# A change to a kernel

A Trainium2 kernel in Tile. Each change is traced through the code before it is run; then its result is given, and at the end why.

## The inputs

From the reference program:

~~~python
D_MODEL = 1024
BATCH = 1
SEQ = 512
DEPTH = 2
GRID_W = 64
Q_BLOCK = 128
ROPE_THETA = 10000.0
EPS = 1e-6
GQA_HEADS = 8
GQA_KV_HEADS = 2
GQA_GROUP = GQA_HEADS // GQA_KV_HEADS
GQA_HEAD_DIM = 64
GQA_WIDTH = GQA_HEADS * GQA_HEAD_DIM
GQA_KV_WIDTH = GQA_KV_HEADS * GQA_HEAD_DIM
MLA_HEADS = 8
MLA_Q_RANK = 256
MLA_KV_RANK = 128
MLA_NOPE_DIM = 64
MLA_ROPE_DIM = 32
MLA_V_DIM = 64
MLA_QK_DIM = MLA_NOPE_DIM + MLA_ROPE_DIM
MLA_WIDTH = MLA_HEADS * MLA_V_DIM
MIX_WIDTH = GQA_WIDTH + MLA_WIDTH
IN_SIZES = (GQA_WIDTH, GQA_KV_WIDTH, GQA_KV_WIDTH, MLA_Q_RANK, MLA_KV_RANK + MLA_ROPE_DIM)
IN_WIDTH = sum(IN_SIZES)
IN_OFFSETS = tuple(int(v) for v in np.cumsum(IN_SIZES)[:-1])
MEM_TOKENS = 256
MEM_HEADS = 4
MEM_HEAD_DIM = 128
MEM_WIDTH = MEM_HEADS * MEM_HEAD_DIM
N_EXPERTS = 16
EXPERT_FF = 512
EC_CAPACITY_FACTOR = 2
kernel_name = "hybrid_gqa_mla_memxattn_ecmoe_encoder"
_drawn_inputs = setup_inputs
def setup_inputs(seed: int = 0) -> dict:
    key = jax.random.key(seed)
    ks = iter(jax.random.split(key, 32))
    L = DEPTH
    def w(shape, fan_in):
        return jax.random.normal(next(ks), shape, jnp.float32) * fan_in ** -0.5
    def gain(shape):
        return 1.0 + 0.02 * jax.random.normal(next(ks), shape, jnp.float32)
    return {
        "x": jax.random.normal(next(ks), (BATCH, SEQ, D_MODEL), jnp.float32),
        "mem": jax.random.normal(next(ks), (BATCH, MEM_TOKENS, D_MODEL), jnp.float32),
        "ln_mix": gain((L, D_MODEL)),
        "w_in": w((L, D_MODEL, IN_WIDTH), D_MODEL),
        "gqa_q_norm": gain((L, GQA_HEAD_DIM)),
        "gqa_k_norm": gain((L, GQA_HEAD_DIM)),
        "mla_q_norm": gain((L, MLA_Q_RANK)),
        "mla_kv_norm": gain((L, MLA_KV_RANK)),
        "w_q_b": w((L, MLA_Q_RANK, MLA_HEADS * MLA_QK_DIM), MLA_Q_RANK),
        "w_kv_b": w((L, MLA_KV_RANK, MLA_HEADS * (MLA_NOPE_DIM + MLA_V_DIM)), MLA_KV_RANK),
        "out_norm_gqa": gain((L, GQA_WIDTH)),
        "out_norm_mla": gain((L, MLA_WIDTH)),
        "w_o": w((L, MIX_WIDTH, D_MODEL), MIX_WIDTH),
        "ln_mem": gain((L, D_MODEL)),
        "ln_mem_kv": gain((L, D_MODEL)),
        "w_mem_q": w((L, D_MODEL, MEM_WIDTH), D_MODEL),
        "w_mem_kv": w((L, D_MODEL, 2 * MEM_WIDTH), D_MODEL),
        "w_mem_o": w((L, MEM_WIDTH, D_MODEL), MEM_WIDTH),
        "ln_ffn": gain((L, D_MODEL)),
        "w_router": w((L, D_MODEL, N_EXPERTS), D_MODEL),
        "w_gate": w((L, N_EXPERTS, D_MODEL, EXPERT_FF), D_MODEL),
        "w_up": w((L, N_EXPERTS, D_MODEL, EXPERT_FF), D_MODEL),
        "w_down": w((L, N_EXPERTS, EXPERT_FF, D_MODEL), EXPERT_FF),
        "ln_final": gain((D_MODEL,)),
    }
def setup_inputs(seed=0):
    import zlib
    import numpy as np
    out = dict(_drawn_inputs(seed))
    spreads = {}
    factors = {'gqa_q_norm': 4.102,
     'gqa_k_norm': 3.811,
     'mla_q_norm': 3.646,
     'out_norm_gqa': 3.047,
     'out_norm_mla': 3.247,
     'ln_mem': 8.0,
     'ln_mem_kv': 8.0,
     'ln_ffn': 3.802,
     'ln_final': 2.922}
    for name, (base, spread) in spreads.items():
        noise = np.random.default_rng([zlib.crc32(name.encode()), seed]).standard_normal(out[name].shape)
        drawn = base * np.exp(spread * noise) if base else spread * noise
        out[name] = __import__('jax').numpy.asarray(drawn.astype(out[name].dtype))
    for name, factor in factors.items():
        out[name] = (out[name] * factor).astype(out[name].dtype)
    return out
~~~

## The kernel

This version passes the check below. Parts that the changes do not touch are left out, as marked.

~~~python
from contextlib import ExitStack
import numpy as np
import concourse.bass as bass
import concourse.tile as tile
from concourse import mybir
from concourse._compat import with_exitstack
F32 = mybir.dt.float32
F32R = mybir.dt.float32r
AF = mybir.ActivationFunctionType
ALU = mybir.AluOpType
AX = mybir.AxisListType
PSUM = bass.MemoryType.PSUM
P = 128
D = 1024
S = 512
L = 2
NB = S // P
ND = D // P
EPS = 1e-6
NE = 16
CAP = 64
FF = 512
EW_KEEP = 2
EW_A = 20
EW_B = 8
P_BUFS = 5
B4 = 12
LA = 4
@with_exitstack
def kernel_body(ctx: ExitStack, tc: tile.TileContext, a: dict, out: bass.AP):
    nc = tc.nc
    const = ctx.enter_context(tc.tile_pool(name="const", bufs=1))
    ew = ctx.enter_context(tc.tile_pool(name="ew", bufs=EW_KEEP))
    ps = ctx.enter_context(tc.tile_pool(name="ps", bufs=8, space=PSUM))
    uid = [0]
    def nm(s):
        uid[0] += 1
        return f"{s}_{uid[0]}"
    def bank():
        return ps.tile([P, 512], F32, tag="ps", name=nm("ps"))
    x = const.tile([P, NB, D], F32, name="x")
    ident = const.tile([P, P], F32, name="ident")
    nc.sync.dma_start(ident, a["ident"])
    gains = const.tile([P, L, 43], F32, name="gains")
# ... lines 45 to 47 left out
    mhalf = const.tile([P, 16], F32, name="mhalf")
    nc.gpsimd.memset(mhalf, -0.5)
    ones = const.tile([P, 1], F32, name="ones")
    nc.gpsimd.memset(ones, 1.0)
    qkg = const.tile([P, L, 128], F32, name="qkg")
    rope_m = const.tile([P, 2, NB, 32], F32, name="rope_m")
    wr = const.tile([P, L, ND, NE], F32, name="wr")
    iota = const.tile([P, CAP], F32, name="iota")
    ident_r = const.tile([P, P], F32R, name="ident_r")
    def late_constants():
        nc.sync.dma_start(qkg, a["qkg"])
        nc.sync.dma_start(rope_m, a["rope_m"])
        nc.sync.dma_start(wr, a["wr"])
        nc.sync.dma_start(iota, a["iota"])
        nc.vector.tensor_copy(ident_r, ident)
    G_MIX, G_MEM, G_MKV, G_FFN, G_CQ, G_CKV, G_OG, G_OM = 0, 8, 16, 24, 32, 34, 35, 39
    def gain(l, base, i):
        return gains[:, l, base + i:base + i + 1]
    def rstd(pool, ss, n, width, tag="rs", eps=EPS):
        v = pool.tile([P, n], F32, tag=tag + "v", name=nm("var"), bufs=2)
        nc.vector.tensor_scalar(v, ss, 1.0 / width, eps, op0=ALU.mult, op1=ALU.add)
        r = pool.tile([P, n], F32, tag=tag, name=nm("rstd"), bufs=2)
        nc.gpsimd.tensor_tensor(out=r, in0=v, in1=mhalf[:, :n], op=ALU.pow)
        return r
    def split(dst_hi, dst_lo, src, scale=1.0):
        if isinstance(scale, float) and scale == 1.0:
            nc.scalar.copy(dst_hi, src)
            nc.vector.tensor_tensor(out=dst_lo, in0=src, in1=dst_hi.bitcast(F32), op=ALU.subtract)
        else:
            nc.scalar.activation(dst_hi, src, AF.Copy, scale=scale)
            nc.vector.scalar_tensor_tensor(out=dst_lo, in0=src, scalar=scale, in1=dst_hi.bitcast(F32),
                                           op0=ALU.mult, op1=ALU.subtract)
    class Weights:
        def __init__(self, pool, chunks):
            self.pool, self.chunks, self.made, self.i = pool, chunks, [], 0
        def make(self, ahead):
            while len(self.made) < min(self.i + ahead, len(self.chunks)):
                src, nk, n = self.chunks[len(self.made)]
                raw = self.pool.tile([P, 2, 512], F32, tag="raw", name=nm("raw"), bufs=3)
                hi = self.pool.tile([P, 2, 512], F32R, tag="whi", name=nm("whi"), bufs=2)
                lo = self.pool.tile([P, 2, 512], F32R, tag="wlo", name=nm("wlo"), bufs=2)
                nc.sync.dma_start(raw[:, :nk, :n], src)
                split(hi[:, :nk, :n], lo[:, :nk, :n], raw[:, :nk, :n])
                self.made.append((hi, lo))
        def get(self):
            self.make(2)
            self.i += 1
            return self.made[self.i - 1]
    def mm3(o, lh, ll, rh, rl, start, stop):
        nc.tensor.matmul(o, lh, rh, start=start, stop=False)
        nc.tensor.matmul(o, ll, rh, start=False, stop=False)
        nc.tensor.matmul(o, lh, rl, start=False, stop=stop)
    def square_sum(ss, src, n, scale=1.0):
        j = const.tile([P, 512], mybir.dt.bfloat16, tag="junk", name=nm("junk"), bufs=1)
        nc.scalar.activation(j[:, :n], src, AF.Square, scale=scale, accum_out=ss)
    class Norm:
        def __init__(self, src):
            self.src = src
            self.ss = const.tile([P, NB, 2], F32, tag="nss", name=nm("nss"), bufs=3)
            self.v = const.tile([P, NB], F32, tag="nv", name=nm("nv"), bufs=3)
            self.r = const.tile([P, NB], F32, tag="nr", name=nm("nr"), bufs=3)
        def half(self, b, n):
            square_sum(self.ss[:, b, n:n + 1], self.src(b)[:, n * 512:(n + 1) * 512], 512)
        def rstd(self, b):
            ss, v = self.ss[:, b, :], self.v[:, b:b + 1]
            nc.vector.tensor_scalar(v, ss[:, 0:1], 1.0 / D, EPS, op0=ALU.mult, op1=ALU.add)
            nc.vector.scalar_tensor_tensor(out=v, in0=ss[:, 1:2], scalar=1.0 / D, in1=v, op0=ALU.mult, op1=ALU.add)
            nc.gpsimd.tensor_tensor(out=self.r[:, b:b + 1], in0=v, in1=mhalf[:, :1], op=ALU.pow)
            return self.r[:, b:b + 1]
        def apply(self, b, dst):
            nc.vector.tensor_scalar(dst, self.src(b), self.rstd(b), None, op0=ALU.mult)
    def x_norm():
        return Norm(lambda b: x[:, b, :])
    def softmax_exp(pool, s, n, groups=1, scale=None):
        m = pool.tile([P, groups], F32, tag="smm", name=nm("smm"), bufs=6)
        nc.vector.tensor_reduce(out=m, in_=s.rearrange("p (g n) -> p g n", g=groups), axis=AX.X, op=ALU.max, negate=True)
        if scale is not None:
            nc.vector.tensor_scalar(m, m, scale, None, op0=ALU.mult)
        p = pool.tile([P, 512], F32, tag="P", name=nm("P"), bufs=P_BUFS)
        z = pool.tile([P, groups], F32, tag="smz", name=nm("smz"), bufs=6)
        for g in range(groups):
            nc.scalar.activation(p[:, g * n:(g + 1) * n], s[:, g * n:(g + 1) * n], AF.Exp,
                                 bias=m[:, g:g + 1], scale=1.0 if scale is None else scale,
                                 accum_out=z[:, g:g + 1])
        return p, z
    def softmax_div(pool, p, z, n, groups=1):
        rz = pool.tile([P, groups], F32, tag="smr", name=nm("smr"), bufs=6)
        nc.vector.reciprocal(out=rz, in_=z)
        for g in range(groups):
            pg = p[:, g * n:(g + 1) * n]
            nc.vector.tensor_scalar(pg, pg, rz[:, g:g + 1], None, op0=ALU.mult)
    ks2 = [[2 * i, 2 * i + 1] for i in range(4)]
    for l in range(L):
        core_s, mix_s = ExitStack(), ExitStack()
        cp = core_s.enter_context(tc.tile_pool(name=f"core{l}", bufs=1, reuse_waits="tile"))
        ap = mix_s.enter_context(tc.tile_pool(name=f"mix{l}", bufs=1, reuse_waits="tile"))
        def b4(shape, dt, n):
            return cp.tile(shape, dt, tag="b4", name=nm(n), bufs=B4)
        chunks = []
        for w, n in (("w_in_a", 384), ("w_in_b", 384), ("w_in_c", 416)):
            chunks += [(a[w][l, i], 2, n) for i in range(4)]
        chunks += [(a["w_q_b"][l, g], 2, 384) for g in range(2)]
        for g in range(2):
            chunks += [(a["w_o"][l, g, n, i], 2, 512) for n in range(2) for i in range(2)]
        for w in ("w_mem_k", "w_mem_v", "w_mem_q"):
            chunks += [(a[w][l, i], 2, 512) for i in range(4)]
        chunks += [(a["w_mem_o"][l, n, i], 2, 512) for n in range(2) for i in range(2)]
        W = Weights(cp, chunks)
        def gemm_tok(his, los, ks, n, mid=(), post=()):
            acc = [bank() for _ in range(NB)]
            nk = sum(len(k) for k in ks)
            for ci, kk in enumerate(ks):
                if ci in mid:
                    mid[ci]()
                wh, wl = W.get()
                for b in range(NB):
                    bs = slice(b * P, (b + 1) * P)
                    for j, k in enumerate(kk):
                        mm3(acc[b][:, :n], his[k][:, bs], los[k][:, bs], wh[:, j, :n], wl[:, j, :n], k == 0, k == nk - 1)
                if ci in post:
                    post[ci]()
            return acc
        def transposed(xn, nblk, base, kper):
            his, los = [], []
            for d in range(ND):
                if d % kper == 0:
                    th = b4([P, kper, nblk * P], F32R, "hTh")
                    tl = b4([P, kper, nblk * P], F32R, "hTl")
                pt = bank()
                for b in range(nblk):
                    nc.tensor.transpose(pt[:, b * P:(b + 1) * P], xn(b)[:, d * P:(d + 1) * P], ident)
                split(th[:, d % kper, :], tl[:, d % kper, :], pt[:, :nblk * P], gain(l, base, d))
                his.append(th[:, d % kper, :])
                los.append(tl[:, d % kper, :])
            return his, los
        def x_transposed(base):
            return transposed(lambda b: x[:, b, :], NB, base, 2)
        W.make(1)
        if l == 0:
            nc.sync.dma_start(x[:, :, 512:1024], xd[:, :, 512:1024])
        W.make(2)
        his, los = x_transposed(G_MIX)
        mix_norm, ev = x_norm(), ap.tile([P, NB], F32, tag="ev", name=nm("ev"))
        def mix_rstd():
            for b in range(NB):
                for n in range(2):
                    mix_norm.half(b, n)
                mix_norm.rstd(b)
            nc.vector.tensor_scalar(ev, mix_norm.v, EPS, None, op0=ALU.mult)
        tabs = {}
        def rope_tables():
            if l == 0:
                late_constants()
            rope_g = ap.tile([P, 2, NB, 64], F32, tag="rope", name=nm("rope_g"))
            nc.sync.dma_start(rope_g, a["rope_g"])
            for nme, goff, sc in (("q", 0, 0.125), ("k", 64, 1.0)):
                g1 = ap.tile([P, 64], F32, tag="g1" + nme, name=nm("g1"))
                nc.gpsimd.tensor_scalar(g1, qkg[:, l, goff:goff + 64], sc, None, op0=ALU.mult)
                tcos = ap.tile([P, NB, 64], F32, tag="tc" + nme, name=nm("tc"))
                tsin = ap.tile([P, NB, 64], F32, tag="ts" + nme, name=nm("ts"))
                nc.gpsimd.tensor_tensor(out=tcos, in0=rope_g[:, 0], in1=g1.unsqueeze(1).broadcast_to([P, NB, 64]),
                                        op=ALU.mult)
                for hf in range(2):
                    o = slice(hf * 32, hf * 32 + 32)
                    i = slice(32 - hf * 32, 64 - hf * 32)
                    nc.gpsimd.tensor_tensor(out=tsin[:, :, o], in0=rope_g[:, 1, :, o],
                                            in1=g1[:, i].unsqueeze(1).broadcast_to([P, NB, 32]), op=ALU.mult)
                tabs[nme] = (tcos, tsin)
        qk = ap.tile([P, NB, 768], F32, tag="u12", name=nm("qk"))
        vg = ap.tile([P, NB, 128], F32, tag="vg", name=nm("vg"))
        cq = ap.tile([P, NB, 416], F32, tag="cq", name=nm("cq"))
        def rope_heads(pt, b, dst, nh, tab):
            w = nh * 64
            j = ap.tile([P, 384], F32, tag="rsq", name=nm("rsq"))
            nc.scalar.square(j[:, :w], pt)
            ss = ap.tile([P, 8], F32, tag="rss", name=nm("rss"), bufs=2)
            nc.vector.tensor_reduce(out=ss[:, :nh], in_=j[:, :w].rearrange("p (h d) -> p h d", d=64), axis=AX.X,
                                    op=ALU.add)
            r = rstd(ap, ss[:, :nh], nh, 64, tag=f"rr{nh}", eps=ev[:, b:b + 1])
            tcos, tsin = tab
            pv = pt.rearrange("p (h d) -> p h d", d=64)
            t1 = ap.tile([P, 384], F32, tag="rt1", name=nm("rt1"), bufs=2)
            t1v = t1[:, :w].rearrange("p (h d) -> p h d", d=64)
            nc.vector.tensor_tensor(out=t1v, in0=pv, in1=tcos[:, b:b + 1, :].broadcast_to([P, nh, 64]), op=ALU.mult)
            t2 = ap.tile([P, 384], F32, tag="rt2", name=nm("rt2"), bufs=2)
            t2v = t2[:, :w].rearrange("p (h d) -> p h d", d=64)
            for hf in range(2):
                o = slice(hf * 32, hf * 32 + 32)
                i = slice(32 - hf * 32, 64 - hf * 32)
                nc.vector.tensor_tensor(out=t2v[:, :, o], in0=pv[:, :, i],
                                        in1=tsin[:, b:b + 1, o].broadcast_to([P, nh, 32]), op=ALU.mult)
            nc.gpsimd.tensor_tensor(out=t1[:, :w], in0=t1[:, :w], in1=t2[:, :w], op=ALU.add)
            for d in dst:
                nc.vector.tensor_tensor(out=d, in0=t1v, in1=r.unsqueeze(2).broadcast_to([P, nh, 64]), op=ALU.mult)
        def q_cols(b, h0, nh):
            return [qk[:, b, h0 * 64:(h0 + nh) * 64].rearrange("p (h d) -> p h d", d=64)]
        acc_a = gemm_tok(his, los, ks2, 384, post={0: lambda: (rope_tables(), mix_rstd())})
        acc_b = gemm_tok(his, los, ks2, 384, post={
            b: lambda b=b: rope_heads(acc_a[b][:, 0:384], b, q_cols(b, 0, 6), 6, tabs["q"]) for b in range(NB)})
        def evac_b(b):
            kc = qk[:, b, 512:768].rearrange("p (h r d) -> p h r d", h=2, r=2)
            rope_heads(acc_b[b][:, 128:256], b, [kc[:, :, r, :] for r in range(2)], 2, tabs["k"])
            rope_heads(acc_b[b][:, 0:128], b, q_cols(b, 6, 2), 2, tabs["q"])
            nc.scalar.activation(vg[:, b, :], acc_b[b][:, 256:384], AF.Copy, scale=mix_norm.r[:, b:b + 1])
        class Unit:
            pass
        def stage_a(u):
            u.p, u.z = softmax_exp(cp, u.pair.score(u.r, u.qb), S)
        def stage_a2(u):
            softmax_div(cp, u.p, u.z, S)
        def stage_b(u):
            if u.w % 4 == 0:
                u.pair.pt = [b4([P, NB, 256], F32, "PT") for _ in range(2)]
            u.pt = u.pair.pt
            pt = bank()
            for tb in range(NB):
                nc.tensor.transpose(pt[:, tb * P:(tb + 1) * P], u.p[:, tb * P:(tb + 1) * P], ident)
            qs = slice(u.qb % 2 * P, u.qb % 2 * P + P)
            nc.scalar.copy(u.pt[u.r][:, :, qs], pt.rearrange("p (t q) -> p t q", t=NB))
        def stage_c(u):
            if u.w % 4 != 3:
# ... lines 269 to 273 left out
            for tb in range(NB):
                for r in range(2):
                    nc.tensor.matmul(o[r * 64:r * 64 + 64, qs], u.pair.v(r, tb), u.pt[r][:, tb, :],
                                     start=tb == 0, stop=tb == NB - 1)
            if u.w == 7:
                u.pair.grp.add(o)
        class Group:
            def __init__(self, gbase, norm=None):
                self.gbase, self.norm, self.h, self.l, self.sq = gbase, norm, [], [], None
            def add(self, o):
                t = b4([P, 2, S], F32R, "oT")
                split(t[:, 0, :], t[:, 1, :], o, gain(l, self.gbase, len(self.h)))
                self.h.append(t[:, 0, :])
                self.l.append(t[:, 1, :])
                s2 = ap.tile([P, S], F32, tag="osq", name=nm("osq"), bufs=2)
                nc.scalar.square(s2, o)
                if self.sq is None:
                    self.sq = s2
                else:
                    nc.gpsimd.tensor_tensor(out=self.sq, in0=self.sq, in1=s2, op=ALU.add)
            def block(self, n, b):
                if b == 0:
                    self.w = [W.get() for _ in range(2)]
                acc = bank()
                bs = slice(b * P, (b + 1) * P)
                for k in range(4):
                    wh, wl = self.w[k // 2]
                    mm3(acc, self.h[k][:, bs], self.l[k][:, bs], wh[:, k % 2, :], wl[:, k % 2, :], k == 0, k == 3)
                if n == 0 and b == 0:
                    pss = bank()
# ... lines 304 to 307 left out
                xs = x[:, b, n * 512:(n + 1) * 512]
                nc.vector.scalar_tensor_tensor(out=xs, in0=acc, scalar=self.r[:, b:b + 1], in1=xs,
                                               op0=ALU.mult, op1=ALU.add)
                if self.norm is not None:
                    self.norm.half(b, n)
            def pieces(self):
                return [lambda n=n, b=b: self.block(n, b) for n in range(2) for b in range(NB)]
        class Pair:
            pass
# ... lines 317 to 321 left out
        def prep_kk():
            kk = ap.tile([P, 2, 2, S], F32R, tag="k8", name=nm("kk"), bufs=2)
            st["kk"] = kk
            for h in range(2):
                pk = bank()
                for b in range(NB):
                    nc.tensor.transpose(pk[:, b * P:(b + 1) * P], qk[:, b, 512 + h * P:512 + h * P + P], ident)
                split(kk[:, h, 0, :], kk[:, h, 1, :], pk)
        def prep_q(hp):
            pq = bank()
            for b in range(NB):
                nc.tensor.transpose(pq[:, b * P:(b + 1) * P], qk[:, b, hp * P:(hp + 1) * P], ident)
            t = ap.tile([P, 2, S], F32R, tag="qm4", name=nm("qs"), bufs=4)
            for r in range(2):
                split(t[r * 64:r * 64 + 64, r, :], t[64 - r * 64:128 - r * 64, r, :], pq[r * 64:r * 64 + 64, :])
            st["q", hp] = t
        def pair_g(hp):
            pr = Pair()
            t, kk, kvh = st["q", hp], st["kk"], hp // 2
            def score(r, qb):
                s = bank()
                for i in range(2):
                    nc.tensor.matmul(s, t[:, r, qb * P:(qb + 1) * P], kk[:, kvh, i, :], start=i == 0, stop=i == 1)
                return s
            pr.score, pr.v, pr.grp = score, (lambda r, tb: vg[:, tb, kvh * 64:kvh * 64 + 64]), grp_g
            return pr
        def kr_rows():
            km = ap.tile([P, 2, 2, S], F32R, tag="k8", name=nm("km"), bufs=2)
            pt = bank()
            for b in range(NB):
                nc.tensor.transpose(pt[:96, b * P:(b + 1) * P], cq[:, b, 320:416], ident)
            for i in range(2):
                split(km[64:96, i, 0, :], km[64:96, i, 1, :], pt[64:96, :])
            st.setdefault("km", []).append(km)
        def mla_t():
            st["cqh"], st["cql"] = [], []
            for d in range(2):
                pt = bank()
                for b in range(NB):
                    nc.tensor.transpose(pt[:, b * P:(b + 1) * P], cq[:, b, d * P:(d + 1) * P], ident)
                t = b4([P, 2, S], F32R, "cqT")
                split(t[:, 0, :], t[:, 1, :], pt, gain(l, G_CQ, d))
                st["cqh"].append(t[:, 0, :])
                st["cql"].append(t[:, 1, :])
            ckvT = b4([P, 2, S], F32R, "ckvT")
            pt = bank()
            for b in range(NB):
                nc.tensor.transpose(pt[:, b * P:(b + 1) * P], cq[:, b, 256:384], ident)
            split(ckvT[:, 0, :], ckvT[:, 1, :], pt, gain(l, G_CKV, 0))
            st["ckvT"] = ckvT
        def mla_q(g, b):
            if g == 0 and b == 0:
                st["qm"] = ap.tile([P, NB, 8, 96], F32, tag="u12", name=nm("qm"))
# ... lines 375 to 377 left out
            wh, wl = st["wq"]
            acc = bank()
            bs = slice(b * P, (b + 1) * P)
            for k in range(2):
                mm3(acc[:, :384], st["cqh"][k][:, bs], st["cql"][k][:, bs], wh[:, k, :384], wl[:, k, :384], k == 0, k == 1)
            av = acc[:, 0:384].rearrange("p (h d) -> p h d", d=96)
            dst = qm[:, b, g * 4:g * 4 + 4, :]
            rq = st["rq"][:, b:b + 1]
            nc.scalar.activation(dst[:, :, 0:64], av[:, :, 0:64], AF.Copy, scale=rq)
            t1 = ap.tile([P, 4, 32], F32, tag="mt1", name=nm("mt1"), bufs=2)
            t2 = ap.tile([P, 4, 32], F32, tag="mt2", name=nm("mt2"), bufs=2)
# ... lines 389 to 394 left out
        def mla_kv_load():
            st["kvraw"] = b4([P, 2, 512], F32, "kvraw")
            nc.sync.dma_start(st["kvraw"], a["w_kv_b"][l])
        def mla_kv():
            wkh = b4([P, 2, 512], F32R, "wk")
            wvh = b4([P, 2, 512], F32R, "wv")
            raw = st["kvraw"]
            split(wkh[:, 0, :], wkh[:, 1, :], raw[:, 0, :])
            split(wvh[:, 0, :], wvh[:, 1, :], raw[:, 1, :])
            st["wkh"], st["wvh"] = wkh, wvh
            st["vm"] = ap.tile([P, NB, 512], F32, tag="vm", name=nm("vm"))
        def mla_v(b):
            acc = bank()
            bs = slice(b * P, (b + 1) * P)
            ckvT, wvh, vm = st["ckvT"], st["wvh"], st["vm"]
            mm3(acc, ckvT[:, 0, bs], ckvT[:, 1, bs], wvh[:, 0, :], wvh[:, 1, :], True, True)
            nc.scalar.copy(vm[:, b, :], acc)
        def prep_mk(hp):
            km, wkh, ckvT = st["km"][hp % 2], st["wkh"], st["ckvT"]
            pk = bank()
            hs = slice(hp * P, hp * P + P)
            mm3(pk, wkh[:, 0, hs], wkh[:, 1, hs], ckvT[:, 0, :], ckvT[:, 1, :], True, True)
            for i in range(2):
                split(km[0:64, i, 0, :], km[0:64, i, 1, :], pk[i * 64:i * 64 + 64, :])
        def prep_mq(h):
            qm = st["qm"]
            pq = bank()
            for b in range(NB):
                nc.tensor.transpose(pq[:96, b * P:(b + 1) * P], qm[:, b, h, :], ident)
            t = ap.tile([P, 2, S], F32R, tag="qm4", name=nm("qmT"), bufs=4)
            split(t[:96, 0, :], t[:96, 1, :], pq[:96, :], msc)
            st["qm", h] = t
        def pair_m(hp):
            pr = Pair()
            ts = [st["qm", 2 * hp + r] for r in range(2)]
            km, vm = st["km"][hp % 2], st["vm"]
            def score(r, qb):
                s = bank()
                bs = slice(qb * P, (qb + 1) * P)
                mm3(s, ts[r][:96, 0, bs], ts[r][:96, 1, bs], km[:96, r, 0, :], km[:96, r, 1, :], True, True)
                return s
            pr.score, pr.grp = score, grp_m
            pr.v = lambda r, tb: vm[:, tb, (2 * hp + r) * 64:(2 * hp + r) * 64 + 64]
            return pr
        hooks = {}
        def at(i, f):
            hooks.setdefault(i, []).append(f)
        at(0, prep_kk)
        for hp in range(4):
            at(max(0, 8 * hp - 2), lambda hp=hp: prep_q(hp))
        at(8, mla_kv_load)
        at(14, mla_t)
        at(15, kr_rows)
        at(16, mla_kv)
        for i in range(4):
            at(17 + i, lambda i=i: mla_v(i))
        for i in range(8):
            at(23 + i, lambda i=i: mla_q(i // 4, i % 4))
        at(33, kr_rows)
        for hp in range(4):
            at(29 + 8 * hp if hp else 31, lambda hp=hp: prep_mk(hp))
            for r in range(2):
                at(30 + r + 8 * hp if hp else 31, lambda h=2 * hp + r: prep_mq(h))
        for i, f in enumerate(grp_g.pieces()):
            at(40 + 2 * i if i < 5 else 60 + 2 * i, f)
        mem_in = {}
        def mem_prelude():
            mn = [b4([P, D], F32, "mn") for _ in range(2)]
            norm = Norm(lambda b: mn[b])
            for b in range(2):
                nc.sync.dma_start(mn[b], a["mem"][:, b, :])
            for b in range(2):
                for n in range(2):
                    norm.half(b, n)
                norm.apply(b, mn[b])
            mem_in["n"] = mn
        class Stream:
            def __init__(self, makers, hooks):
                self.makers, self.hooks, self.units, self.t = makers, hooks, [], 0
                self.n = 8 * len(makers)
            def step(self):
                t, n, units = self.t, self.n, self.units
                self.t += 1
                for f in self.hooks.get(t, ()):
                    f()
                if t < n:
                    if t % 8 == 0:
                        self.cur = self.makers[t // 8]()
                    u = Unit()
                    u.pair, u.w = self.cur, t % 8
                    u.r, u.qb = u.w % 2, u.w // 2
                    units.append(u)
                    stage_a(u)
                if 0 <= t - 1 < n:
                    stage_a2(units[t - 1])
                if 0 <= t - LA < n:
                    stage_b(units[t - LA])
                if 0 <= t - LA - 1 < n:
                    stage_c(units[t - LA - 1])
            def finish(self):
                last = max(self.n + LA, max(self.hooks))
                while self.t <= last:
                    self.step()
        stream = Stream([lambda hp=hp: pair_g(hp) for hp in range(4)] + [lambda hp=hp: pair_m(hp) for hp in range(4)],
                        hooks)
        acc = gemm_tok(his, los, ks2, 416, mid={3: stream.step},
                       post={0: lambda: (evac_b(0), evac_b(1)), 1: lambda: (evac_b(2), evac_b(3))})
        css = ap.tile([P, 2, NB], F32, tag="css", name=nm("css"))
        for b in range(NB):
            r = mix_norm.r[:, b:b + 1]
            nc.scalar.activation(cq[:, b, :], acc[b][:, 0:416], AF.Copy, scale=r)
        def mla_sums(b):
            for i, sl in enumerate((slice(0, 256), slice(256, 384))):
                j = ap.tile([P, 256], F32, tag="cjunk", name=nm("cjunk"))
                c = cq[:, b, sl]
                nc.vector.scalar_tensor_tensor(out=j[:, :c.shape[-1]], in0=c, scalar=1.0, in1=c, op0=ALU.mult,
                                               op1=ALU.mult, accum_out=css[:, i, b:b + 1])
        def mla_norm():
            st["rq"] = rstd(ap, css[:, 0, :], NB, 256, tag="rcq")
            rkv = rstd(ap, css[:, 1, :], NB, 128, tag="rckv")
            kt1 = ap.tile([P, NB, 32], F32, tag="kt1", name=nm("kt1"))
            kt2 = ap.tile([P, NB, 32], F32, tag="kt2", name=nm("kt2"))
            kr = cq[:, :, 384:416]
            nc.gpsimd.tensor_tensor(out=kt1, in0=kr, in1=rope_m[:, 0], op=ALU.mult)
            nc.gpsimd.tensor_tensor(out=kt2[:, :, 0:16], in0=kr[:, :, 16:32], in1=rope_m[:, 1, :, 0:16], op=ALU.mult)
            nc.gpsimd.tensor_tensor(out=kt2[:, :, 16:32], in0=kr[:, :, 0:16], in1=rope_m[:, 1, :, 16:32], op=ALU.mult)
            nc.gpsimd.tensor_tensor(out=kr, in0=kt1, in1=kt2, op=ALU.add)
            for b in range(NB):
                nc.vector.tensor_scalar(cq[:, b, 256:384], cq[:, b, 256:384], rkv[:, b:b + 1], None, op0=ALU.mult)
        for b in range(NB):
            hooks.setdefault(4 + b, []).append(lambda b=b: mla_sums(b))
        hooks[8].append(mla_norm)
        at(62, mem_prelude)
        stream.finish()
        for f in grp_m.pieces():
            f()
        mix_s.close()
        mn = mem_in["n"]
        mh, ml = transposed(lambda b: mn[b], 2, G_MKV, 4)
        kT = b4([P, 4, 256], F32, "kT")
        vv = b4([P, 2, 512], F32, "vv")
        acc = [bank() for _ in range(4)]
        for i in range(4):
            wh, wl = W.get()
            for h in range(4):
                for j in range(2):
                    k = 2 * i + j
                    hs = slice(h * P, (h + 1) * P)
                    mm3(acc[h][:, :256], wh[:, j, hs], wl[:, j, hs], mh[k], ml[k], k == 0, k == 7)
        for h in range(4):
            nc.scalar.copy(kT[:, h, :], acc[h][:, :256])
        acc = [bank() for _ in range(2)]
        for i in range(4):
            wh, wl = W.get()
            for m in range(2):
                for j in range(2):
                    k = 2 * i + j
                    ms = slice(m * P, (m + 1) * P)
                    mm3(acc[m], mh[k][:, ms], ml[k][:, ms], wh[:, j, :], wl[:, j, :], k == 0, k == 7)
        for m in range(2):
            nc.scalar.copy(vv[:, m, :], acc[m])
        his, los = x_transposed(G_MEM)
        for b in range(NB):
            mem_norm.rstd(b)
        acc = [bank() for _ in range(4)]
        for i in range(4):
            wh, wl = W.get()
            for h in range(4):
                for j in range(2):
                    k = 2 * i + j
                    hs = slice(h * P, (h + 1) * P)
                    mm3(acc[h], wh[:, j, hs], wl[:, j, hs], his[k], los[k], k == 0, k == 7)
        qT = []
        for h in range(4):
            if h % 2 == 0:
                t = b4([P, 2, S], F32, "qT")
            nc.scalar.activation(t[:, h % 2, :], acc[h], AF.Copy, scale=float(128 ** -0.5))
            qT.append(t[:, h % 2, :])
        oh, ol = [], []
        units = [(hp, qb) for hp in range(2) for qb in range(NB)]
        probs = {}
        pts = {}
        la = 4
        for i in range(len(units) + la):
            if i < len(units):
                hp, qb = units[i]
                s = bank()
                bs = slice(qb * P, (qb + 1) * P)
                for r in range(2):
                    nc.tensor.matmul(s[:, r * 256:r * 256 + 256], qT[2 * hp + r][:, bs], kT[:, 2 * hp + r, :],
                                     start=True, stop=True)
                probs[i] = softmax_exp(cp, s, 256, groups=2, scale=mem_norm.r[:, qb:qb + 1])
            if 0 <= i - 1 < len(units):
                softmax_div(cp, *probs[i - 1], 256, groups=2)
            if i - la < 0:
# ... lines 590 to 594 left out
            bs = slice(qb * P, (qb + 1) * P)
            pt = bank()
            for j in range(4):
                nc.tensor.transpose(pt[:, j * P:(j + 1) * P], p[:, j * P:(j + 1) * P], ident)
            nc.scalar.copy(pts[0][:, :, bs], pt[:, 0:256].rearrange("p (m q) -> p m q", m=2))
            nc.vector.tensor_copy(pts[1][:, :, bs], pt[:, 256:512].rearrange("p (m q) -> p m q", m=2))
            if qb == NB - 1:
                for r in range(2):
# ... lines 603 to 607 left out
                    split(t[:, 0, :], t[:, 1, :], o)
                    oh.append(t[:, 0, :])
                    ol.append(t[:, 1, :])
        ffn_norm = x_norm()
        wrg = cp.tile([P, ND, NE], F32, tag="wrg", name=nm("wrg"))
# ... lines 613 to 615 left out
        lg = const.tile([P, NB, NE], F32, tag="lg", name=nm("lg"))
        wo = {}
        def out_block(n, b):
            if b == 0:
                wo[n] = [W.get() for _ in range(2)]
            acc = bank()
            bs = slice(b * P, (b + 1) * P)
            for k in range(4):
                wh, wl = wo[n][k // 2]
                mm3(acc, oh[k][:, bs], ol[k][:, bs], wh[:, k % 2, :], wl[:, k % 2, :], k == 0, k == 3)
            xs = x[:, b, n * 512:(n + 1) * 512]
            nc.vector.tensor_tensor(out=xs, in0=acc, in1=xs, op=ALU.add)
            ffn_norm.half(b, n)
            if n == 1:
                ffn_norm.rstd(b)
        ht = {}
        def features(n, b):
            if n == 0:
                ht[b] = b4([P, ND, P], F32, "rht")
            pt = bank()
            for i in range(4):
                d = n * 4 + i
                nc.tensor.transpose(pt[:, i * P:(i + 1) * P], x[:, b, d * P:(d + 1) * P], ident)
            src = pt.rearrange("p (d t) -> p d t", d=4)
            nc.scalar.copy(ht[b][:, n * 4:n * 4 + 2, :], src[:, 0:2])
            nc.vector.tensor_copy(ht[b][:, n * 4 + 2:n * 4 + 4, :], src[:, 2:4])
        def logits(n, b):
            if n == 0:
                plg[b] = bank()
            for d in range(n * 4, n * 4 + 4):
                nc.tensor.matmul(plg[b][:, 0:NE], ht[b][:, d, :], wrg[:, d, :], start=d == 0, stop=d == ND - 1)
        def scaled(b):
            nc.vector.tensor_scalar(lg[:, b, :], plg[b][:, 0:NE], ffn_norm.r[:, b:b + 1], None, op0=ALU.mult)
        order = [(n, b) for n in range(2) for b in range(NB)]
        for i in range(len(order) + 3):
            if i < len(order):
                out_block(*order[i])
# ... lines 653 to 660 left out
        mp = moe.enter_context(tc.tile_pool(name=f"moe{l}", bufs=1, reuse_waits="tile"))
        ewa = moe.enter_context(tc.tile_pool(name=f"ewa{l}", bufs=EW_A, side="right", reuse_waits="tile"))
        xh = mp.tile([P, NB, D], F32R, name=nm("xh"))
        xl = mp.tile([P, NB, D], F32R, name=nm("xl"))
        aff = mp.tile([P, NB, NE], F32, name=nm("aff"))
        affr = mp.tile([P, NB, NE, 2], F32, name=nm("affr"))
        pos = mp.tile([P, 4, NB, 4], F32, name=nm("pos"))
        ewb = moe.enter_context(tc.tile_pool(name=f"ewb{l}", bufs=EW_B, reuse_waits="tile"))
        rsb = ffn_norm.r.unsqueeze(2).broadcast_to([P, NB, NE])
        mxl = mp.tile([P, NB], F32, name=nm("mxl"))
# ... lines 671 to 673 left out
        zl = mp.tile([P, NB], F32, name=nm("zl"))
        nc.vector.tensor_reduce(out=zl, in_=aff, axis=AX.X, op=ALU.add)
        rzl = mp.tile([P, NB], F32, name=nm("rzl"))
# ... lines 677 to 686 left out
        wk = mp.tile([NE, S], F32, tag="sg", name=nm("wk"))
        m8 = mp.tile([NE, CAP], F32, name=nm("m8"))
# ... lines 689 to 694 left out
        cs = mp.tile([NE, S], F32, tag="hT", name=nm("cs"))
# ... lines 696 to 705 left out
        def chunk(e, c):
            pool, tag, bufs = slots.pop(0)
            t = pool.tile([P, 1024], F32, tag=tag, name=nm("ew"), bufs=bufs)
            nc.sync.dma_start(t, a["moe"][l, e, c])
            return t
        class Experts:
            pass
        def gather(g):
            oh = mp.tile([P, NB, 256], F32R, tag="oh", name=nm("oh"), bufs=1)
# ... lines 715 to 719 left out
            for i, e in enumerate(prs):
                e.p = 2 * g + i
                e.xg = mp.tile([P, ND, P], F32, tag="xg", name=nm("xg"), bufs=3)
            def fill(d):
                pg = bank()
                for b in range(NB):
                    nc.tensor.matmul(pg[:, :256], xh[:, b, d * P:(d + 1) * P], oh[:, b, :], start=b == 0, stop=False)
                    nc.tensor.matmul(pg[:, :256], xl[:, b, d * P:(d + 1) * P], oh[:, b, :], start=False,
                                     stop=b == NB - 1)
                for i, e in enumerate(prs):
                    nc.scalar.activation(e.xg[:, d, :], pg[:, i * P:i * P + P], AF.Copy, scale=gain(l, G_FFN, d))
            for i, e in enumerate(prs):
                e.oh = oh[:, :, i * P:i * P + P]
                e.fill = [lambda d=d: fill(d) for d in range(ND)] if i == 0 else []
            return prs
        def select(e):
# ... lines 736 to 739 left out
            e.sel = mp.tile([P, S], F32R, tag="sel", name=nm("sel"), bufs=2)
# ... lines 741 to 746 left out
            e.gt = mp.tile([P, 2], F32, tag="gt", name=nm("gt"), bufs=2)
            nc.vector.tensor_copy(e.gt[0:64, :], pgt[0:64, 0:2])
            nc.vector.tensor_copy(e.gt[64:128, :], pgt[64:128, 2:4])
        def up_half(e, acc, w, kc):
            for j in range(4):
                k = kc * 4 + j
                if j % 2 == 0:
                    ch = [chunk(2 * e.p + i, w * 4 + k // 2) for i in range(2)]
                while e.fill and len(e.fill) > ND - 3 - k:
                    e.fill.pop(0)()
                for i in range(2):
                    nc.tensor.matmul(acc[i * 64:i * 64 + 64, :], e.xg[:, k, i * 64:i * 64 + 64],
                                     ch[i][:, j % 2 * 512:j % 2 * 512 + 512], start=k == 0, stop=k == 7)
        def hid_t(e):
            pH = bank()
            for f in range(4):
                nc.tensor.transpose(pH[:, f * P:(f + 1) * P], e.hid[:, f * P:(f + 1) * P], ident)
            e.hT = mp.tile([P, 4, P], F32, tag="hT", name=nm("hT"), bufs=1)
            nc.scalar.copy(e.hT, pH.rearrange("p (f s) -> p f s", f=4))
        def down(e):
# ... lines 767 to 774 left out
            for n in range(2):
                t = mp.tile([P, 2, 512], F32R, tag="y", name=nm("y"), bufs=2)
                split(t[:, 0, :], t[:, 1, :], py[n])
                e.y.append((t[:, 0, :], t[:, 1, :]))
        def scatter(e):
            for n in range(2):
                ns = slice(n * 512, n * 512 + 512)
                for b in range(NB):
                    o = bank()
                    sl = e.sel[:, b * P:(b + 1) * P]
                    for i in range(2):
                        nc.tensor.matmul(o, sl, e.y[n][i], start=i == 0, stop=i == 1)
                    nc.vector.tensor_tensor(out=x[:, b, ns], in0=o, in1=x[:, b, ns], op=ALU.add)
                    if l == L - 1 and e.p == NE // 2 - 1:
                        last_norm.half(b, n)
        last_norm = x_norm()
        prev = None
        for g in range(4):
            for e in gather(g):
# ... lines 794 to 806 left out
                sg = mp.tile([P, FF], F32, tag="sg", name=nm("sg"), bufs=1)
                nc.scalar.activation(sg, ag, AF.Silu, scale=e.gt[:, 1:2])
                nc.vector.scalar_tensor_tensor(out=sg, in0=au, scalar=e.gt[:, 0:1], in1=sg, op0=ALU.mult, op1=ALU.mult)
                e.hid = sg
# ... lines 811 to 815 left out
    fp = ctx.enter_context(tc.tile_pool(name="fin", bufs=1))
    lnf = fp.tile([P, D], F32, name="lnf")
    nc.sync.dma_start(lnf, a["lnf"])
    for b in range(NB):
        r = last_norm.rstd(b)
        o = fp.tile([P, D], F32, tag="fo", name=nm("fo"), bufs=4)
        nc.vector.scalar_tensor_tensor(out=o, in0=x[:, b, :], scalar=r, in1=lnf, op0=ALU.mult, op1=ALU.mult)
        nc.sync.dma_start(out[b * P:(b + 1) * P, :], o)
def _rope_tables(rot):
    axis = rot // 2
    row = np.repeat(np.arange(S // 64, dtype=np.float32), 64)
    col = np.tile(np.arange(64, dtype=np.float32), S // 64)
    inv = np.float32(10000.0) ** (-np.arange(0, axis, 2, dtype=np.float32) / np.float32(axis))
    ang = np.concatenate([row[:, None] * inv[None, :], col[:, None] * inv[None, :]], axis=-1).astype(np.float32)
    c, s = np.cos(ang), np.sin(ang)
    t = np.stack([np.concatenate([c, c], -1), np.concatenate([-s, s], -1)])
    return np.ascontiguousarray(t.reshape(2, NB, P, rot).transpose(2, 0, 1, 3)).astype(np.float32)
def _layout(i):
    def kchunk(w, nk):
        l, k, n = w.shape
        return np.ascontiguousarray(w.reshape(l, k // (P * nk), nk, P, n).transpose(0, 1, 3, 2, 4))
    def cols(g):
        return g.reshape(L, -1, P)
    a = {}
    a["x"] = np.ascontiguousarray(i["x"].reshape(S, D))
    a["mem"] = np.ascontiguousarray(i["mem"].reshape(2, P, D).transpose(1, 0, 2))
    g = np.concatenate([cols(i[n]) for n in ("ln_mix", "ln_mem", "ln_mem_kv", "ln_ffn", "mla_q_norm", "mla_kv_norm",
                                             "out_norm_gqa", "out_norm_mla")], axis=1)
    a["gains"] = np.ascontiguousarray(g.transpose(2, 0, 1))
    qk = np.concatenate([i["gqa_q_norm"], i["gqa_k_norm"]], axis=1)
    a["qkg"] = np.ascontiguousarray(np.broadcast_to(qk[None], (P, L, 128)))
    a["lnf"] = np.ascontiguousarray(np.broadcast_to(i["ln_final"][None], (P, D)))
    a["wr"] = np.ascontiguousarray(i["w_router"].reshape(L, ND, P, NE).transpose(2, 0, 1, 3))
    a["rope_g"] = _rope_tables(64)
    a["rope_m"] = _rope_tables(32)
    a["iota"] = np.ascontiguousarray(np.broadcast_to(np.arange(1, CAP + 1, dtype=np.float32)[None], (P, CAP)))
    a["ident"] = np.eye(P, dtype=np.float32)
    w = i["w_in"]
    a["w_in_a"] = kchunk(w[:, :, 0:384], 2)
    a["w_in_b"] = kchunk(w[:, :, 384:768], 2)
    a["w_in_c"] = kchunk(w[:, :, 768:1184], 2)
    a["w_q_b"] = np.concatenate([kchunk(i["w_q_b"][:, :, g * 384:g * 384 + 384], 2) for g in range(2)], axis=1)
    kv = i["w_kv_b"].reshape(L, P, 8, 2, 64)
    a["w_kv_b"] = np.ascontiguousarray(kv.transpose(0, 1, 3, 2, 4).reshape(L, P, 2, 512))
    wo = i["w_o"].reshape(L, 2, 2, 2, P, 2, 512)
    a["w_o"] = np.ascontiguousarray(wo.transpose(0, 1, 5, 2, 4, 3, 6))
    a["w_mem_q"] = kchunk(i["w_mem_q"], 2)
    a["w_mem_k"] = kchunk(i["w_mem_kv"][:, :, 0:512], 2)
    a["w_mem_v"] = kchunk(i["w_mem_kv"][:, :, 512:1024], 2)
    wm = i["w_mem_o"].reshape(L, 2, 2, P, 2, 512)
    a["w_mem_o"] = np.ascontiguousarray(wm.transpose(0, 4, 1, 3, 2, 5))
    moe = np.empty((L, NE, 12, P, 1024), np.float32)
    for n, name in enumerate(("w_gate", "w_up")):
        m = i[name].reshape(L, NE, 4, 2, P, FF).transpose(0, 1, 2, 4, 3, 5)
        moe[:, :, 4 * n:4 * n + 4] = m.reshape(L, NE, 4, P, 1024)
# ... lines 871 to 873 left out
def kernel(**inputs):
    import concourse.bacc as bacc
    from concourse.bass_utils import run_bass_kernel_spmd
    arrays = _layout({k: np.asarray(v) for k, v in inputs.items()})
    nc = bacc.Bacc("TRN2", target_bir_lowering=False, num_devices=1)
    aps = {k: nc.dram_tensor(k, v.shape, mybir.dt.from_np(v.dtype), kind="ExternalInput").ap()
           for k, v in arrays.items()}
    out = nc.dram_tensor("out", (S, D), F32, kind="ExternalOutput").ap()
    with tile.TileContext(nc) as tc:
        kernel_body(tc, aps, out)
    r = run_bass_kernel_spmd(nc, [arrays], core_ids=[0])
    return r.results[0]["out"].reshape(1, S, D)
~~~

## The check

Each version is built for the chip and then run in the instruction-level simulator with its race detector on. The run must end, and the outputs must be finite and agree with the reference within bounds. A version can fail by a data race, a semaphore race, a deadlock, NaN or inf, wrong values, a read of memory that it has not written, or a refusal by the build. The simulator fills memory that was never written with NaN and refuses most reads of bytes that still belong to an earlier tile. Tile gives a tile its slot at its first write; tiles of one tag take their slots in the order in which the code first writes them, while other ready work may be reordered; a deadlock over slots is found when the kernel is built.

## Change 1, to the kernel above

~~~diff
--- before.py
+++ after.py
@@ -26,6 +26,7 @@
 P_BUFS = 5
 B4 = 12
 LA = 4
+EARLY = [(1, 3), (2, 1), (2, 3), (3, 0), (3, 1), (3, 2)]
 @with_exitstack
 def kernel_body(ctx: ExitStack, tc: tile.TileContext, a: dict, out: bass.AP):
     nc = tc.nc
@@ -153,19 +154,17 @@
             chunks += [(a[w][l, i], 2, 512) for i in range(4)]
         chunks += [(a["w_mem_o"][l, n, i], 2, 512) for n in range(2) for i in range(2)]
         W = Weights(cp, chunks)
-        def gemm_tok(his, los, ks, n, mid=(), post=()):
+        def gemm_tok(his, los, ks, n, post=()):
             acc = [bank() for _ in range(NB)]
             nk = sum(len(k) for k in ks)
             for ci, kk in enumerate(ks):
-                if ci in mid:
-                    mid[ci]()
                 wh, wl = W.get()
                 for b in range(NB):
                     bs = slice(b * P, (b + 1) * P)
                     for j, k in enumerate(kk):
                         mm3(acc[b][:, :n], his[k][:, bs], los[k][:, bs], wh[:, j, :n], wl[:, j, :n], k == 0, k == nk - 1)
-                if ci in post:
-                    post[ci]()
+                    if (ci, b) in post:
+                        post[ci, b]()
             return acc
         def transposed(xn, nblk, base, kper):
             his, los = [], []
@@ -218,6 +217,7 @@
         cq = ap.tile([P, NB, 416], F32, tag="cq", name=nm("cq"))
         def rope_heads(pt, b, dst, nh, tab):
             w = nh * 64
+            pt = pt[:, :w]
             j = ap.tile([P, 384], F32, tag="rsq", name=nm("rsq"))
             nc.scalar.square(j[:, :w], pt)
             ss = ap.tile([P, 8], F32, tag="rss", name=nm("rss"), bufs=2)
@@ -241,14 +241,15 @@
                 nc.vector.tensor_tensor(out=d, in0=t1v, in1=r.unsqueeze(2).broadcast_to([P, nh, 64]), op=ALU.mult)
         def q_cols(b, h0, nh):
             return [qk[:, b, h0 * 64:(h0 + nh) * 64].rearrange("p (h d) -> p h d", d=64)]
-        acc_a = gemm_tok(his, los, ks2, 384, post={0: lambda: (rope_tables(), mix_rstd())})
-        acc_b = gemm_tok(his, los, ks2, 384, post={
-            b: lambda b=b: rope_heads(acc_a[b][:, 0:384], b, q_cols(b, 0, 6), 6, tabs["q"]) for b in range(NB)})
+        acc_a = gemm_tok(his, los, ks2, 384, post={(0, 3): lambda: (rope_tables(), mix_rstd())})
+        def evac_a(b):
+            kc = qk[:, b, 512:768].rearrange("p (h r d) -> p h r d", h=2, r=2)
+            rope_heads(acc_a[b][:, 0:128], b, [kc[:, :, r, :] for r in range(2)], 2, tabs["k"])
+            rope_heads(acc_a[b][:, 256:384], b, q_cols(b, 0, 2), 2, tabs["q"])
+            nc.scalar.activation(vg[:, b, :], acc_a[b][:, 128:256], AF.Copy, scale=mix_norm.r[:, b:b + 1])
+        acc_b = gemm_tok(his, los, ks2, 384, post={(0, b): lambda b=b: evac_a(b) for b in range(NB)})
         def evac_b(b):
-            kc = qk[:, b, 512:768].rearrange("p (h r d) -> p h r d", h=2, r=2)
-            rope_heads(acc_b[b][:, 128:256], b, [kc[:, :, r, :] for r in range(2)], 2, tabs["k"])
-            rope_heads(acc_b[b][:, 0:128], b, q_cols(b, 6, 2), 2, tabs["q"])
-            nc.scalar.activation(vg[:, b, :], acc_b[b][:, 256:384], AF.Copy, scale=mix_norm.r[:, b:b + 1])
+            rope_heads(acc_b[b], b, q_cols(b, 2, 6), 6, tabs["q"])
         class Unit:
             pass
         def stage_a(u):
@@ -497,8 +498,10 @@
                     self.step()
         stream = Stream([lambda hp=hp: pair_g(hp) for hp in range(4)] + [lambda hp=hp: pair_m(hp) for hp in range(4)],
                         hooks)
-        acc = gemm_tok(his, los, ks2, 416, mid={3: stream.step},
-                       post={0: lambda: (evac_b(0), evac_b(1)), 1: lambda: (evac_b(2), evac_b(3))})
+        post = {(0, b): lambda b=b: evac_b(b) for b in range(NB)}
+        for cb in EARLY:
+            post[cb] = stream.step
+        acc = gemm_tok(his, los, ks2, 416, post=post)
         css = ap.tile([P, 2, NB], F32, tag="css", name=nm("css"))
         for b in range(NB):
             r = mix_norm.r[:, b:b + 1]
@@ -522,8 +525,8 @@
             for b in range(NB):
                 nc.vector.tensor_scalar(cq[:, b, 256:384], cq[:, b, 256:384], rkv[:, b:b + 1], None, op0=ALU.mult)
         for b in range(NB):
-            hooks.setdefault(4 + b, []).append(lambda b=b: mla_sums(b))
-        hooks[8].append(mla_norm)
+            hooks.setdefault(len(EARLY) + 1 + b, []).append(lambda b=b: mla_sums(b))
+        hooks[len(EARLY) + NB].append(mla_norm)
         at(62, mem_prelude)
         stream.finish()
         for f in grp_m.pieces():
@@ -851,8 +854,8 @@
     a["iota"] = np.ascontiguousarray(np.broadcast_to(np.arange(1, CAP + 1, dtype=np.float32)[None], (P, CAP)))
     a["ident"] = np.eye(P, dtype=np.float32)
     w = i["w_in"]
-    a["w_in_a"] = kchunk(w[:, :, 0:384], 2)
-    a["w_in_b"] = kchunk(w[:, :, 384:768], 2)
+    a["w_in_a"] = kchunk(np.concatenate([w[:, :, 512:768], w[:, :, 0:128]], axis=2), 2)
+    a["w_in_b"] = kchunk(w[:, :, 128:512], 2)
     a["w_in_c"] = kchunk(w[:, :, 768:1184], 2)
     a["w_q_b"] = np.concatenate([kchunk(i["w_q_b"][:, :, g * 384:g * 384 + 384], 2) for g in range(2)], axis=1)
     kv = i["w_kv_b"].reshape(L, P, 8, 2, 64)
~~~

### Trace

**Step 1. The hunks in order.**
- `EARLY` holds six (chunk, block) pairs.
- `gemm_tok` drops `mid`, and `post` is now keyed `(ci, b)` inside the block loop.
- `rope_heads` slices `pt` to `w` columns.
- `evac_a` is new and reads `acc_a`: k, v and q heads 0 and 1. `evac_b` handles q heads 2 to 7. Tile `qk`, tile `vg` and tags `rr2`, `rr6`, `rt1`, `rt2`, `rsq` are involved.
- The third gemm runs `evac_b` at `(0, b)` and `stream.step` at the six `EARLY` keys. Tags `ps`, `b4`, `P` and `qm4` are touched earlier than before.
- `mla_sums` moves from steps 4..7 to steps 7..10, and `mla_norm` from step 8 to step 10.
- `_layout` repacks `w_in_a` and `w_in_b`.

**Step 2. Do the repacked columns match the readers?** `IN_SIZES` puts q at 0:512, k at 512:640, v at 640:768. `w_in_a` is `w[512:768]` followed by `w[0:128]`, giving k at 0:128, v at 128:256, q heads 0 and 1 at 256:384. `evac_a` reads `acc_a[b][:, 0:128]` with `tabs["k"]`, `[:, 256:384]` with `q_cols(b, 0, 2)`, and `[:, 128:256]` into `vg`. All three agree. `w_in_b` is columns 128:512, which is heads 2 to 7, and `evac_b` writes `q_cols(b, 2, 6)`, columns 128:512 of `qk`. Widths are 256+128=384 and 384, so `kchunk` yields the same shapes and the chunk list's `384` holds. Together with `kc` at 512:768, `qk` is fully written.

**Step 3. The `pt[:, :w]` slice.** `evac_b` passes the whole `acc_b[b]` of [128, 512]; `w` is 384, so only columns written by `mm3(acc[b][:, :n])` with n = 384 are read. In `evac_a` the operand is already 128 wide and `w` is 128. Nothing reads the unwritten 384:512. In the multiply `in0=pv` is the only PSUM input beside an SBUF table, which is within the one-PSUM-input limit the Trainium skill gives for VectorE.

**Step 4. Are names set before the callbacks run?** For the first gemm the only key is `(0, 3)`, the point after chunk 0's last block. That is where the old `post[0]` ran. It fills `tabs`, `mix_norm.r` and `ev`. The second gemm's callbacks at `(0, 0)`..`(0, 3)` call `evac_a`, defined before it, with `acc_a` bound by the returned first gemm. `evac_b` runs at `(0, b)` of the third gemm, after `acc_b` is bound. The lambdas bind `b=b`. `EARLY` starts at chunk 1, so no key overwrites an `evac_b` entry. No printed call still passes `mid`.

**Step 5. PSUM slots, with eight banks in tag `ps`.** The first gemm holds four. The second gemm's four first writes take the other four, freed by the transposes. The third gemm's `acc[0]` needs a bank of `acc_a`, whose readers were all issued in the second gemm's `(0, b)` callbacks. They depend on finished `acc_a` sums and the norm, not on the third gemm. So `acc_c[0..3]` obtain slots.

The first `stream.step` falls at `(1, 3)`, after all four `evac_b` calls at chunk 0, so four banks become free without later PE work. With `acc_c` holding four, step 0 needs two for `pk`, one for `pq`, one for the score: exactly four.

Middle trip t=3 needs one score bank. Last early trips t=4 and t=5 need one score bank plus one transpose bank. Each is released by ACT or DVE work that depends on earlier code. Does `stage_c` keep a bank open? At t=5 it is entered for unit 0, `u.w` = 0, where `if u.w % 4 != 3` applies; its body is left out in part. Unit 3, the first with `w % 4 == 3`, arrives at t=8, in `finish`, after the four `cq` copies that free `acc_c`. No slot cycle appears.

**Step 6. Could an early step read something not yet produced?** At t=0 the hooks are `prep_kk`, reading `qk[:, b, 512:768]`, and `prep_q(0)`, reading `qk[:, b, 0:128]`. Both come from `evac_a`, issued in the second gemm. Units 0 to 5 belong to pair 0, so `score` uses only `st["q", 0]` and `kk`. `prep_q(1)` is hooked at 8*1-2 = 6, outside the early range, and reads columns 128:256, written by `evac_b` at `(0, b)`. `vg` is needed only in the matmuls of `stage_c`, later still.

**Step 7. The `b4` tag, twelve slots.** `x_transposed` with `kper` 2 makes four `hTh` and four `hTl`, eight tiles held until the third gemm's last chunk. The new occupant inside the gemm is `PT`: t=4 runs `stage_b` on unit 0 with `u.w % 4 == 0`, two tiles, total ten. At t=5 unit 1 has w=1 and adds none. The next are `kvraw` at t=8 (eleventh) and two more `PT` at t=8; the thirteenth needs an `hT` slot, and all gemm matmuls reading those were issued before. Ten within twelve leaves no cycle, and no tile size changes.

**Step 8. `P` and softmax tags.** `P_BUFS` is 5. Units 0..4 take five slots at t=0..4. At t=4 `stage_a` comes before `stage_b(unit 0)`, still the fifth slot. Unit 5 at t=5 waits for unit 0's transposes, issued at t=4. `smm` and `smz` have six, `smr` six, and their readers are in the current or next step. PE interleaves these transposes with open gemm groups, but those accumulate in other banks, so a `start` there cannot clear `acc_c`'s bits: the zero region named by the Trainium skill is one bank.

**Step 9. The moved hooks.** `len(EARLY)+1+b` is 7, 8, 9, 10; `hooks[len(EARLY)+NB]` is `hooks[10]`, which the b=3 `setdefault` created, and `mla_norm` is appended after `mla_sums(3)`. After the gemm `self.t` is 6, so none has been skipped. `cq` is copied before `finish`. `mla_norm` rewrites `cq` at 10, before `mla_t` at 14, `kr_rows` at 15 and `mla_q` at 23, which uses `st["rq"]`. All four columns of `css` are filled by then.

**Step 10. Small tags in `rope_heads`.** `rr2` is created twice per `evac_a` with two buffers, `rr6` once per `evac_b`; each `r` is consumed within its own call. `rsq` has one buffer, read at once by the reduce. A later call waits only for an earlier one, so the chain is forward. The tag set and shapes are those already present, so space is unchanged.

**Step 11. Weighing.** No fault was found. The riskiest new access is the early stream work, with four accumulators open in eight banks and eight `hT` tiles in twelve slots. It is closed by `post = {(0, b): lambda b=b: evac_b(b) ...}` completing before `(1, 3)`, and by `u.w % 4` in `stage_b` limiting the early `PT` pairs to one. The residual doubt lies in the left-out lines of `stage_c` and in the slot choice within `ps`. The forecast is that the version passes.

Verdict before the run: it passes the check (chance of passing: 89 in 100).

### Result

The version passed the check.

## Why change 1 passed

A near version read memory that it had not written, or went out of bounds:

~~~text
RuntimeError: Attempt to read data for sbuf tensor css_203_878 (id: 187) accessed memory that's partially uninitialized
~~~

From that version to this one:

~~~diff
--- before.py
+++ after.py
@@ -526,6 +526,6 @@
                 nc.vector.tensor_scalar(cq[:, b, 256:384], cq[:, b, 256:384], rkv[:, b:b + 1], None, op0=ALU.mult)
         for b in range(NB):
-            hooks.setdefault(4 + b, []).append(lambda b=b: mla_sums(b))
-        hooks[8].append(mla_norm)
+            hooks.setdefault(len(EARLY) + 1 + b, []).append(lambda b=b: mla_sums(b))
+        hooks[len(EARLY) + NB].append(mla_norm)
         at(62, mem_prelude)
         stream.finish()
~~~

The easiest place to break was the registration of the `mla_sums` hooks. `css` is created, and those hooks are added, only after `gemm_tok` returns. By then the six keys of `EARLY` have called `stream.step` for t = 0 to 5, leaving `self.t` at 6. `step` looks up `self.hooks.get(t, ())` once per t, so a hook added under a number already passed never runs.

The near version kept `4 + b`: keys 4, 5, 6, 7. Keys 4 and 5 had gone by, so `mla_sums(0)` and `mla_sums(1)` never ran and two of the four block columns of `css` stayed unwritten. At 8 `mla_norm` read `css[:, 0, :]`; the message names `css_203_878` as partially uninitialized.

With `len(EARLY) + 1 + b` the keys are 7, 8, 9, 10, all still ahead, and `hooks[len(EARLY) + NB]` puts `mla_norm` last in the list of step 10, behind `mla_sums(3)`. The first kernel ran only t = 0 inside the gemm, so 4 was still ahead there. The rule comes from the code; the simulator's refusal of unwritten memory shows the break. Behaviour on the chip: not run.

The trace in hindsight. The forecast was right. Step 9 decided it: "After the gemm `self.t` is 6, so none has been skipped", with keys 7 to 10 and all four `css` columns filled before `mla_norm`. Step 11 ranked the open accumulators and `b4` slots as riskiest, while the near run failed over the hook numbers that step 9 had closed. Step 7 overcounts in one place: chunk `ci` of each gemm reads only pair `ci` of the `hTh` and `hTl` tiles, so the first pair has its last reader in the third gemm's chunk 0 and not all eight are held until its last chunk; ten is an upper bound and the conclusion stands. Step 5 left part of `stage_c` open; the build and simulator pass settle its slot doubt for this version.

To carry over. When a change runs more steps of a hook-driven stream before later code registers its hooks, compare every late-registered step number with the counter's value at registration, since a hook under a passed number silently never runs.
